# A change to a kernel

A Trainium2 kernel in raw Bass. Each change is traced through the code before it is run; then its result is given, and at the end why.

## The inputs

From the reference program:

~~~python
D_MODEL = 2048
BATCH = 1
SEQ = 256
DEPTH = 1
LRU_WIDTH = 2560
LRU_HEADS = 20
LRU_HEAD_DIM = LRU_WIDTH // LRU_HEADS
LRU_CONV = 4
LRU_CONV_LEFT = 2
LRU_C = 8.0
CONV_WIDTH = 2048
CONV_GROUPS = 16
SHORT_CONV = 3
SHORT_CONV_LEFT = 1
D_FF = 4 * D_MODEL
ALPHA = float((2 * DEPTH) ** 0.25)
BETA = float((8 * DEPTH) ** -0.25)
LN_EPS = 1e-5
SPLIT_SIZES = (LRU_WIDTH, CONV_WIDTH, CONV_WIDTH, CONV_WIDTH, D_MODEL, D_MODEL)
SPLIT_POINTS = tuple(int(v) for v in np.cumsum(SPLIT_SIZES)[:-1])
IN_COLS = int(sum(SPLIT_SIZES))
_first_inputs = first_inputs
_narrow_inputs = first_inputs
HEAD_DIM = 64
A_HEADS = 8
A_WIDTH = A_HEADS * HEAD_DIM
DILATED_PAIRS = ((128, 1), (512, 4), (2048, 16))
B_WIDTH = 512
CONV_WIDTH_2 = 31
C_Q_HEADS = 16
C_KV_HEADS = 2
C_WIDTH = C_Q_HEADS * HEAD_DIM
C_WINDOW = 128
MIX_WIDTH = A_WIDTH + B_WIDTH + C_WIDTH
IN_WIDTH = sum(IN_WIDTHS)
D_FF_2 = -(-(8 * D_MODEL) // (3 * 256)) * 256
BLOCK = 128
EPS = 1e-6
def setup_inputs(seed=0):
    out = dict(first_inputs(seed))
    for name, value in second_inputs(seed + 1).items():
        if name != "x":
            out[name + "_2"] = value
    return out
def setup_inputs(seed=0):
    import zlib
    import numpy as np
    out = dict(_drawn_inputs(seed))
    spreads = {}
    factors = {'mlp_b2': 8.0,
     'norm1_g_2': 8.0,
     'w_in_2': 8.0,
     'a_q_g_2': 8.0,
     'a_k_g_2': 8.0,
     'conv_w_2': 8.0,
     'conv_b_2': 200.0,
     'conv_ln_g_2': 200.0,
     'conv_ln_b_2': 200.0,
     'c_q_g_2': 8.0,
     'c_k_g_2': 8.0,
     'c_sinks_2': 21.434,
     'w_out_2': 8.0,
     'norm2_g_2': 8.0,
     'w_gate_2': 8.0,
     'w_up_2': 8.0,
     'w_down_2': 8.0}
    for name, (base, spread) in spreads.items():
        noise = np.random.default_rng([zlib.crc32(name.encode()), seed]).standard_normal(out[name].shape)
        drawn = base * np.exp(spread * noise) if base else spread * noise
        out[name] = __import__('jax').numpy.asarray(drawn.astype(out[name].dtype))
    for name, factor in factors.items():
        out[name] = (out[name] * factor).astype(out[name].dtype)
    return out
~~~

## The kernel

This version passes the check below. Parts that the changes do not touch are left out, as marked.

~~~python
from contextlib import ExitStack
import numpy as np
import concourse.bass as bass
from concourse import mybir
P = 128
S = 256
D = 2048
LRU_W, LRU_HEADS = 2560, 20
CONV_W = 2048
D_FF = 4 * D
D_FF2 = 5632
A_HEADS, C_HEADS, C_KV, HD = 8, 16, 2, 64
# ... lines 13 to 18 left out
N8, N10 = 8 * P, 10 * P
RING = 4
# ... lines 21 to 43 left out
class Steps:
    def __init__(self, eng, sem):
        self.eng, self.sem, self.base, self.n = eng, sem, 0, 0
    def done(self, ins):
        ins.then_inc(self.sem, 1)
        self.n += 1
        return self.n
    def need(self, n=None):
        self.eng.wait_ge(self.sem, self.base + (self.n if n is None else n))
    def enter(self, i, per):
        self.before, self.per = self.base + self.n, per
        self.base, self.n = self.before + i * per, 0
# ... lines 56 to 60 left out
def ds(a, n):
    return slice(a, a + n) if isinstance(a, int) else bass.ds(a, n)
def build(nc, x_in, prm_in, const_in, w8, w10, out):
    with ExitStack() as ctx:
# ... lines 65 to 68 left out
        w_raw = sb("w_raw", [P, RING, N10])
# ... lines 70 to 74 left out
        def in_turn(name, size, *phases):
            made = [region(*tensors) for tensors in phases]
            sb(name, [P, size])
            return made
# ... lines 79 to 83 left out
        (series, _, b3), (hh,), (mx, x_res), (t_raw,), (tlo, thi, q_acc), (res, bconv, probs, probs_t, vt), (_, squares2), (_, f_acc, xs_hi) = in_turn(
# ... lines 85 to 89 left out
            [("t_raw", [P, 2, 3 * 512], F32)],
            [("tlo", [P, 2, 3 * 512], F32R), ("thi", [P, 2, 3 * 512], F32R),
# ... lines 92 to 99 left out
        (v32,), (m32,), (squares,), (mixc,), (ff,) = in_turn(
# ... lines 101 to 105 left out
            [("ff", [P, 8, 2 * S], F32R)])
        (gates, aa, tt), (vv,), (zz,), (zt, ff_last), (bug, hsq, hnb, cqt, ckt, aqt), (x2,) = in_turn(
# ... lines 108 to 116 left out
            [("x2", [P, KT, 2 * S], F32R)])
# ... lines 118 to 127 left out
        (half, padded), (f_q,), (s_sum, zs_hi) = in_turn(
# ... lines 129 to 131 left out
            [("s_sum", [P, 4, 3, P], F32), ("zs_hi", [P, 4, P], F32R)])
        s_hi_of, s_lo_of = w_hi[:, :, N8:N10], w_lo[:, :, N8:N10]
        pairs = hid[:, :, :, :].rearrange("p a (g e) (h t) -> p (a g) e h t", e=2, h=2)
# ... lines 135 to 159 left out
        GA = ctx.enter_context(nc.psum_tensor("ps_a", [P, SN, 512], F32))
        GB = ctx.enter_context(nc.psum_tensor("ps_b", [P, SN, 512], F32))
# ... lines 162 to 167 left out
        pe_piece = sem("pe_piece")
# ... lines 169 to 193 left out
        ff_made, ff_hi, ff_lo, res_seed = sem("ff_made"), sem("ff_hi"), sem("ff_lo"), sem("res_seed")
# ... lines 195 to 210 left out
        t1_made, t_made, t_hi, t_lo, t_used = (sem(n) for n in ("t1_made", "t_made", "t_hi", "t_lo", "t_used"))
        hid_relu, s_made, s_hi, s_lo = sem("hid_relu"), sem("s_made"), sem("s_hi"), sem("s_lo")
# ... lines 213 to 232 left out
        def sums_of(nn):
            return GA[:, 2 * nn:2 * nn + 2, :]
        def down_sums_of(nn):
            return GA[:, 2 * (nn % 2):2 * (nn % 2) + 2, :]
        def as_features(banks):
            return banks.rearrange("p b (j s) -> p (b j) s", j=2)
        def sums_of_ff(g):
            if g == 2:
                return lambda n: (zs_hi[:, n, :], zs_lo[:, n, :])
            return lambda n: (s_hi_of[:, n, g * P:g * P + P], s_lo_of[:, n, g * P:g * P + P])
        def sums_of_x2(g):
            return lambda n: (ys_hi[:, n, :], ys_lo[:, n, :]) if g == 4 else (xs_hi[:, n, g, :], xs_lo[:, n, g, :])
        def product_operands(src, summed, k, g, r0, main, mixed, hi, lo):
            def tile(k, t):
                return src[:, k, t * P:t * P + P], src[:, k, S + t * P:S + t * P + P]
            def piece(r, h):
                return w_hi[:, r, 512 * h:512 * h + 512], w_lo[:, r, 512 * h:512 * h + 512]
            def mixed_piece(n):
                return hi[:, g, 512 * n:512 * n + 512], lo[:, g, 512 * n:512 * n + 512]
            return dict(m1=(mixed[:, 0, :], tile(k, 0), piece(r0, 0)),
                        m2=(main[:, 0, :], tile(k + 1, 0), piece(r0, 1)),
                        m3=(main[:, 2, :], summed(3), piece(r0 + 1, 1)),
                        m4=(main[:, 1, :], tile(k + 1, 1), mixed_piece(2)),
                        m5=(mixed[:, 1, :], summed(0), piece(r0 + 1, 0)),
                        m6=(mixed[:, 2, :], summed(1), mixed_piece(0)),
                        m7=(mixed[:, 3, :], summed(2), mixed_piece(1)))
# ... lines 259 to 274 left out
        def _(sp):
            def quad(q, src, at, width):
                for r in range(RING):
                    sp.wait_ge(lo_even if r % 2 == 0 else lo_odd, 2 * q - 1 + r // 2)
                    sp.dma_start(w_raw[:, r, 0:width], src[ds(at + r, 1), :, :].rearrange("a p n -> (a p) n")
                                 ).then_inc(raw_in[r], 16)
            for b in range(8):
# ... lines 282 to 284 left out
                sp.dma_start(w_raw[:, b % 4, 0:N8], w8[b, :, :]).then_inc(raw_in[b % 4], 16)
# ... lines 286 to 305 left out
            def four(q, pieces):
                for r, at in enumerate(pieces):
                    sp.wait_ge(lo_even if r % 2 == 0 else lo_odd, 2 * q - 1 + r // 2)
                    sp.dma_start(w_raw[:, r, 0:N8], w8[at, :, :]).then_inc(raw_in[r], 16)
            def again(s):
                sp.dma_start(x_res[:, s % 2, :, :], x_in[:, SN * s:SN * s + SN, :]).then_inc(x_back[s], 16)
            sp.wait_ge(pe_piece, 4 * 62)
# ... lines 313 to 319 left out
            def listed(q, at, pieces):
                for r, piece in enumerate(pieces):
                    sp.wait_ge(lo_even if r % 2 == 0 else lo_odd, 2 * q - 1 + r // 2)
                    sp.dma_start(w_raw[:, r, 0:N8], w8[ds(at + piece, 1), :, :].rearrange("a p n -> (a p) n")
# ... lines 324 to 378 left out
        def _(pe):
# ... lines 380 to 388 left out
            def strip(q, e, group, src, kt, need, per=8, gates_of=None, gates_in=None, nout=SN, free=None,
                      free_bank=None, r0=0, ks=None, at=0, turns=True, by_pairs=False, opened=False):
                tiles = [(k, j) for k in ks or range(kt) for j in range(nout)]
                main = per if gates_of is None else per - 2
                if free is not None:
                    free()
                pieces = [tiles[first:first + main] for first in range(0, len(tiles), main)]
                def slot(p):
                    return q + (p + r0) // 4, (p + r0) % 4
                def high(p, needed, begins, by_bank=False):
# ... lines 399 to 401 left out
                    for o, (k, j) in sorted(order, key=lambda o: o[1][1]) if by_bank else order:
# ... lines 403 to 406 left out
                        last = nc.tensor.matmul(group[:, j, :], w_hi[:, r, o * P:o * P + P], moving(src, at + k),
                                                start=begins and k == 0 and not opened,
                                                stop=not begins and k == kt - 1)
                    return last
                def low(p, needed, begins):
                    piece, r = slot(p)
                    lo_ready(piece, r)
                    for o, (k, j) in enumerate(pieces[p]):
                        if j == 0:
                            needed(k)
                        last = nc.tensor.matmul(group[:, j, 0:S], w_lo[:, r, o * P:o * P + P],
                                                moving(src, at + k)[:, 0:S],
                                                start=begins and k == 0 and not opened, stop=not begins and k == kt - 1)
                    return last
                if not by_pairs:
                    for p in range(len(pieces)):
# ... lines 423 to 430 left out
                        last.then_inc(pe_piece, 1)
                    return
                for p in range(0, len(pieces), 2):
                    if p % 4 == 0:
                        high(p, need, True)
                        high(p + 1, need, True)
                        low(p, nothing, False).then_inc(pe_piece, 1)
                        low(p + 1, nothing, False).then_inc(pe_piece, 1)
                    else:
                        low(p, need, True)
                        low(p + 1, need, True)
                        high(p, nothing, False).then_inc(pe_piece, 1)
                        high(p + 1, nothing, False).then_inc(pe_piece, 1)
# ... lines 444 to 465 left out
            def three(s, q, e, odd):
                main, other = (GA, GB) if odd else (GB, GA)
                strip(q, e, main, xx, KT, nothing, per=10, gates_of=s, gates_in=other, free=out_before(e))
                strip(q + 2, e + 1, other, xx, KT, nothing, free_bank=lambda j: pe.wait_ge(gate_out, 8 * s - 3 + j))
                strip(q + 4, e + 2, main, xx, KT, nothing, free=out_before(e + 2))
# ... lines 471 to 488 left out
            def token_pieces(pieces, banks, src, kt, need, apart=None, begun=False):
# ... lines 490 to 494 left out
                for o, ((k, to, at, n), t, r, ends) in enumerate(in_turn):
                    if to == 0 and t == 0:
                        need(k)
                    hi, lo = w_hi[:, r, at:at + n], w_lo[:, r, at:at + n]
                    x_hi, x_lo = src[:, k, t * P:t * P + P], src[:, k, S + t * P:S + t * P + P]
                    dst = banks[:, t, to:to + n]
                    nc.tensor.matmul(dst, x_hi, hi, start=k == 0 and not begun, stop=False)
                    nc.tensor.matmul(dst, x_hi, lo, start=False, stop=False)
                    last = nc.tensor.matmul(dst, x_lo, hi, start=False, stop=k == kt - 1)
                    if t == 1 and ends:
                        last.then_inc(pe_piece, 1)
# ... lines 506 to 525 left out
            def keep_busy(passes, bank):
                for _ in range(passes):
                    nc.tensor.matmul(bank, zero[:, 0:1].to_broadcast([P, P]), zero[:, 0:1].to_broadcast([P, 2 * S]),
# ... lines 529 to 577 left out
            def turn_normed(n, b):
# ... lines 579 to 585 left out
                for t, made in enumerate((norm_tok0[n], norm_tok1[n])):
                    pe.wait_ge(made, b + 1)
# ... lines 588 to 604 left out
            def column_sum(tile, done, bank):
                nc.tensor.matmul(bank, ones[:, :], tile, start=True, stop=True).then_inc(done, 1)
# ... lines 607 to 619 left out
                if b >= 2:
                    pe.wait_ge(seed_kept, b - 1)
                for j in range(SN):
                    for t in range(2):
                        last = nc.tensor.transpose(W2_BANKS[b % 2][:, t, j * P:j * P + P],
                                                   res[:, SN * b + j, t * P:t * P + P], ident)
                last.then_inc(seed_turned, 1)
            def plain_pieces(q, r, src, k, bank, first, last):
                piece_ready(q, r)
                for n in range(2):
                    cols = slice(512 * n, 512 * n + 512)
                    hi, lo = w_hi[:, r, cols], w_lo[:, r, cols]
                    for t in range(2):
# ... lines 633 to 639 stand in the diff
            def up_strip(q, e, free):
                strip(q, e, GB, xx, KT, nothing, free=free)
            def product(operands, begins, ends):
                bank, (a_hi, a_lo), (b_hi, b_lo) = operands
# ... lines 644 to 656 stand in the diff
                    ready()
                product(m["m6"], begins, ends)
# ... lines 659 to 665 stand in the diff
                piece_ready(q, 1)
                product(m["m3"], True, False)
                pe.wait_ge(t_hi, done + 1)
                pe.wait_ge(t_lo, done + 1)
                product(m["m4"], True, False)
                first_two()
                product(m["m1"], True, False).then_inc(pe_piece, 1)
                product(m["m5"], True, False).then_inc(pe_piece, 1)
                last_two()
                product(m["m6"], True, False)
                product(m["m7"], True, False).then_inc(t_used, 1)
            def grouped(i, pair, q):
                n, buf = 2 * i + pair, 1 - pair
                need = need_ff(2 * i)
                need(0)
                pe.wait_ge(acc_out, 2 * n)
                pe.wait_ge(s_hi, i + 1)
                pe.wait_ge(s_lo, i + 1)
                seven_main_first(3 * n - 3, q, product_operands(ff, sums_of_ff(0), 0, buf, 0, GA, GB, thi, tlo),
                                 lambda: pe.wait_ge(up_first, n),
# ... lines 686 to 694 stand in the diff
                        if c == 0 and begin is not None:
                            begin(nn)
                        pieces = [(q + c, 2 * nn + h, two_tiles(4 * c + 2 * h)) for h in range(2)]
                        if apart is not None and (c, nn) == (1, 1):
                            token_pieces(pieces, banks(nn), src, 8, need, apart)
                            continue
                        for _, r, runs in pieces:
                            if beside is not None:
                                beside(c, r)
                            token_pieces([(q + c, r, runs)], banks(nn), src, 8, need)
            def seeds_beside(c, r):
                at = ((0, 2), (0, 3), (1, 1), (1, 2))
                if (c, r) in at:
# ... lines 708 to 719 left out
            in_order(80, sums_of, ff, need_ff(0), beside=seeds_beside)
# ... lines 721 to 728 left out
            in_order(134, lambda nn: W2_BANKS[nn], ff_last, need_ff(14))
            in_order(136, sums_of, ff_last, nothing, begin=lambda nn: pe.wait_ge(acc_out, 27 + nn), apart=z_half)
# ... lines 731 to 740 left out
            def rms_beside(n, at, need, ready, src, bank):
                def need_and_sum(k):
                    need(k)
                    if k == at:
                        ready()
                        pe.wait_ge(sq_summed, n - 1)
                        column_sum(src[:, 0, :], nvar[n], bank)
# ... lines 748 to 754 left out
            def turn_heads(x):
                pe.wait_ge(head_norm, x + 1)
                for j in range(SN if x else 1):
                    for t in range(2):
                        bank = 2 * (x % 2 == 0) + j // 2
                        last = nc.tensor.transpose(GB[:, bank, (j % 2) * S + t * P:(j % 2) * S + t * P + P],
# ... lines 761 to 846 left out
            def narrow_piece(m, banks, p):
# ... lines 848 to 863 left out
                                            mix_tile(k)[:, 0:S], start=False, stop=k == 3 and j % 2 == 1)
                last.then_inc(pe_piece, 1)
            for m, (s, p) in enumerate(MIX_PIECES, MIX_AT):
                beside(m)
                if p == 4:
                    pe.wait_ge(*((head_kept, 5) if s == 0 else (v_kept, 2)))
                narrow_piece(m, GB[:, 2 - 2 * s:4 - 2 * s, :], p)
            strip(157, E_MIX + 2, GA, mix_tile, KT, nothing, free=lambda: pe.wait_ge(mix_lo, 12))
            strip(159, E_MIX + 3, GB, mix_tile, KT, nothing, free=out_before(E_MIX + 3))
            def need_n2(k):
                if k % 4 == 0:
                    pe.wait_ge(xx_hi, 4 * XX_N2 + k // 4 + 1)
                    pe.wait_ge(xx_lo, 4 * XX_N2 + k // 4 + 1)
# ... lines 877 to 883 stand in the diff
                    for t in range(2):
                        last = nc.tensor.transpose(banks[:, j // 2, (j % 2) * S + t * P:(j % 2) * S + t * P + P],
                                                   by_halves[:, 1, t, j * P:j * P + P], ident)
                last.then_inc(ff_turned, 1)
            def ff_kept(i):
                pe.wait_ge(ff_hi, 17 + i)
                pe.wait_ge(ff_lo, 17 + i)
            def x2_seven(g, place, count, n, buf, q, r0, ready=None, opens=False):
                seven_products(place == 0, place == count - 1, n + place, q, r0,
                               product_operands(x2, sums_of_x2(g), 2 * SUMMED_PAIRS[g], buf, r0, GB, GA, f_hi, f_lo), ready, opens)
            def first_gate_up(q, n):
                both(q, 0, 0, GB, (every, every))
                turn_product(0, GA[:, 2:4, :])
# ... lines 897 to 905 left out
            def gate_up(i, q, n, buf):
                pe.wait_ge(acc_out, 4 * i + 28)
                x2_seven(4, 0, 5, n, buf, q, 0, lambda: pe.wait_ge(acc_out, 4 * i + 29), True)
                both(q, 2, 1, GB, (none, (False, True)))
                x2_seven(0, 1, 5, n, 1 - buf, q + 1, 0)
                x2_seven(1, 2, 5, n, buf, q + 1, 2)
                both(q + 2, 0, 4, GB)
                x2_seven(2, 3, 5, n, 1 - buf, q + 2, 2)
                x2_seven(3, 4, 5, n, buf, q + 3, 0)
                both(q + 3, 2, 7, GB)
            def down(i, q, b):
                for nn in range(4):
                    if nn < 2:
                        pe.wait_ge(q_kept, 2 * i + 25 + nn)
                    else:
# ... lines 921 to 927 stand in the diff
            for p in range(8):
                if p % 2 == 0:
                    need_n2(2 * p)
                if p == 7:
                    pe.wait_ge(strip_out, outs(E_FF2))
                    pe.wait_ge(sq_summed, 2)
                    token_sums(squares2)
                both(161 + p // 2, 2 * (p % 2), p, GA, (every, every) if p == 0 else (none, none))
            pe.wait_ge(tok_root, 2)
            first_gate_up(165, 39)
            down(1, 169, 0)
            with pe.Fori(0, 4) as c:
                for k in range(2):
# ... lines 941 to 957 left out
            for j in range(3):
# ... lines 959 to 964 left out
                strip(225 + j // 2, e, psum[1 - j % 2], ff, 4, nothing, r0=2 * (j % 2), opened=True)
            pe.wait_ge(strip_out, outs(E_FF2 + 2))
            open_sums(3, GA)
            for r in (2, 3):
                hi_ready(226, r)
                lo_ready(226, r)
                for j in range(SN):
                    for k in (2 * r - 4, 2 * r - 3):
                        cols = slice((k % 2 * SN + j) * P, (k % 2 * SN + j) * P + P)
                        x_hi, x_lo = ff[:, k, 0:S], ff[:, k, S:2 * S]
                        nc.tensor.matmul(GA[:, j, 0:S], w_hi[:, r, cols], x_hi, start=False, stop=False)
                        nc.tensor.matmul(GA[:, j, 0:S], w_hi[:, r, cols], x_lo, start=False, stop=False)
# ... lines 977 to 980 left out
        def _(act):
            def split(q, r, width=N8):
                act.wait_ge(raw_in[r], 16 * q + 16)
                if not (isinstance(q, int) and q == 0):
                    act.wait_ge(pe_piece, 4 * q + r - 3)
                act.activation(w_hi[:, r, 0:width], w_raw[:, r, 0:width], ACT.Copy).then_inc(hi_done, 1)
            def splits(q, width=N8, slots=range(RING)):
                for r in slots:
                    split(q, r, width)
            def halves(e, pieces, group, nout=SN):
                act.wait_ge(pe_piece, pieces)
                if not (isinstance(e, int) and e == 0):
                    act.wait_ge(strip_out, outs(e))
                act.activation(half[:, 0:nout, :], group[:, 0:nout, S:2 * S], ACT.Copy).then_inc(half_out, 1)
            def hi_of(dst, src, made, n, done):
                act.wait_ge(made, n)
                act.activation(dst, src, ACT.Copy).then_inc(done, 1)
            for b in range(8):
                act.wait_ge(x_loaded[b], 16)
                act.activation(xx[:, 2 * b:2 * b + 2, 0:S], zz[:, 2 * b:2 * b + 2, :], ACT.Copy).then_inc(x_high, 1)
                split(b // 4, b % 4)
# ... lines 1002 to 1009 left out
            split(4, 3, N10)
# ... lines 1011 to 1016 left out
            def three(s, q, e, odd, conv, wide):
                main, other = (GA, GB) if odd else (GB, GA)
                for g in range(8):
                    if g < 7:
                        split(q + 1 + g // 4, g % 4, N10 if g < 4 else N8)
                    if g == 0:
                        act.wait_ge(h_lo, s)
                    act.wait_ge(pe_piece, 4 * q + g + 1)
# ... lines 1025 to 1029 left out
                split(q + 2, 3)
                halves(e, 4 * q + 8, main)
                split(q + 3, 0)
                of_r(aa, s, ACT.Exp, 0)
                split(q + 3, 1)
                of_r(aa, s, ACT.Exp, 1).then_inc(a_ready, 1)
                split(q + 3, 2)
                of_r(tt, s, ACT.Tanh, 0)
                split(q + 3, 3)
                of_r(tt, s, ACT.Tanh, 1).then_inc(tanh_ready, 1)
                split(q + 4, 0)
# ... lines 1041 to 1045 left out
                split(q + 4, 1)
# ... lines 1047 to 1050 left out
                split(q + 5, 0)
# ... lines 1052 to 1056 left out
                halves(e + 2, 4 * q + 24, main)
                split(q + 6, 3, wide)
# ... lines 1059 to 1070 left out
            def gate(q, banks, which):
                act.wait_ge(pe_piece, 4 * q + 8)
# ... lines 1073 to 1086 left out
            for r in range(RING):
                split(35, r)
# ... lines 1089 to 1103 left out
            for b in range(3):
                split(65, b)
                m_hi_of(b)
            split(65, 3)
# ... lines 1108 to 1113 left out
            def keep_sums(s):
                act.wait_ge(pe_piece, 4 * (68 + 2 * s))
# ... lines 1116 to 1140 left out
            def high(n, first, end):
                if n == 0:
                    return act.activation(xx[:, first:end, 0:S], res[:, first:end, :], ACT.Copy)
                for k in range(first, end):
# ... lines 1145 to 1156 left out
            def first_blocks(n, q):
# ... lines 1158 to 1168 left out
                if n == 0:
                    split(q, 2)
# ... lines 1171 to 1173 left out
                split(q, 3)
# ... lines 1175 to 1181 left out
                split(q + 1, 3)
# ... lines 1183 to 1189 left out
            def rms_root(n, bank):
                act.wait_ge(nvar[n], 1)
                act.activation(rms[:, :], bank, ACT.Sqrt, scale=1.0 / D, bias=eps[:, 1:2]).then_inc(nsd[n], 1)
# ... lines 1193 to 1198 left out
                    normalise(0, 1)
            first_blocks(0, 74)
            def keep_seed(b):
                act.wait_ge(seed_turned, b + 1)
                act.activation(zt[:, :, b, :], W2_BANKS[b % 2], ACT.Copy).then_inc(seed_kept, 1)
            def split_group(n, q, r0):
                split(q, r0)
                act.wait_ge(t1_made, n + 1)
                split(q, r0 + 1)
            def t_high(n, buf, hi=thi, raw=t_raw):
                hi_of(hi[:, buf, :], raw[:, buf, :], t_made, n + 1, t_hi)
            def ff_high(dst, i, k):
                hi_of(dst[:, 4 * k:4 * k + 4, 0:S], hid[:, k, :, :], ff_made, 2 * i + k + 1, ff_hi)
# ... lines 1212 to 1218 stand in the diff
                act.wait_ge(pe_piece, 4 * q + 8)
# ... lines 1220 to 1225 stand in the diff
                    last = act.activation(hid[:, k, j, :], hid[:, k, j, :], ACT.Relu,
                                          bias=prm[:, ds(COL["b1"] + 4 * k + j + 8 * i, 1)])
                last.then_inc(hid_relu, 1)
# ... lines 1229 to 1243 stand in the diff
            def mlp(i, between=None):
                q = 8 * i + 80
                group_end(q, i + 1, 0, 6 * i - 3, 1)
                if between is not None:
                    between()
                splits(q + 3)
                strip_end(q + 2, E_MLP + 2 * i + 3, None, 6 * i, 0)
                group_end(q + 4, i + 1, 1, 6 * i, 0)
            splits(76)
            halves(E_MLP, 4 * 74 + 8, GB)
            splits(77)
            squared(0, 0)
            splits(78)
# ... lines 1257 to 1265 left out
            split(81, 2)
            keep_seed(1)
            split(81, 3)
            split(82, 0)
            keep_seed(2)
            split(82, 1)
# ... lines 1272 to 1285 left out
            mlp(6, lambda: ff_high(ff_last, 7, 0))
            ff_high(ff_last, 7, 1)
# ... lines 1288 to 1297 left out
            split(138, 2)
            first_blocks(1, 138)
            for b in range(4):
                res_square(2, b)
                split(140, b)
            halves(E_IN2, 4 * 140, GB)
            splits(141)
            split(142, 0)
# ... lines 1306 to 1336 left out
            def head_squares(x):
                act.wait_ge(pe_piece, 4 * Q0 + HEADS_END[x])
# ... lines 1339 to 1351 left out
            def keep_values(end, tiles, banks):
                act.wait_ge(pe_piece, 4 * Q0 + end)
# ... lines 1354 to 1395 left out
            def next_inputs(b):
                act.wait_ge(strip_out, outs(E_MIX + b + 1))
                gained_hi(x2, b, "n2_g")
                res_square(3, b)
            for m in range(MIX_END):
# ... lines 1401 to 1403 left out
                split(Q0 + (m + 3) // 4, (m + 3) % 4)
                beside(m)
            split(157, 3)
# ... lines 1407 to 1412 left out
            split(159, 3)
            split(160, 0)
# ... lines 1415 to 1418 left out
            split(161, 3)
# ... lines 1420 to 1428 left out
            def ff_high_of(i, b, banks):
                hi_of(ff[:, 4 * b:4 * b + 4, 0:S], as_features(banks), ff_turned, i + 1, ff_hi)
            def raw_x2(to, first, tiles):
                for j in range(tiles):
                    k = first + j
# ... lines 1434 to 1436 left out
            def two_sevens_high(q, n, buf):
                splits(q, N8, (0, 1))
                split_group(n, q, 2)
                t_high(n, buf, f_hi, f_raw)
                split_group(n + 1, q + 1, 0)
                t_high(n + 1, 1 - buf, f_hi, f_raw)
                splits(q + 1, N8, (2, 3))
            def first_sevens_high(q, n, buf):
                split_group(n, q, 0)
                t_high(n, buf, f_hi, f_raw)
                splits(q, N8, (2, 3))
                split_group(n + 1, q + 1, 0)
                t_high(n + 1, 1 - buf, f_hi, f_raw)
                split_group(n + 2, q + 1, 2)
                t_high(n + 2, buf, f_hi, f_raw)
# ... lines 1452 to 1469 left out
            act.wait_ge(s_made, 8)
# ... lines 1471 to 1475 left out
            act.wait_ge(pe_piece, 4 * 165)
            act.wait_ge(rms_ready, 2)
            silu(GA[:, 0:2, :])
            act.wait_ge(t1_made, 40)
            split(165, 3)
            t_high(39, 0, f_hi, f_raw)
            split_group(40, 166, 0)
            ff_high_of(0, 0, GA[:, 2:4, :])
            t_high(40, 1, f_hi, f_raw)
# ... lines 1485 to 1499 left out
        def _(dve):
            own = Steps(dve, dve_step)
            def lo(q, r, width=N8):
                dve.wait_ge(hi_done, 4 * q + r + 1)
                if not (isinstance(q, int) and q == 0):
                    dve.wait_ge(pe_piece, 4 * q + r - 3)
                dve.tensor_tensor(w_lo[:, r, 0:width], w_raw[:, r, 0:width], w_hi[:, r, 0:width].bitcast(F32),
                                  ALU.subtract).then_inc(lo_even if r % 2 == 0 else lo_odd, 1)
            def los(q, width=N8, slots=range(RING)):
                for r in slots:
                    lo(q, r, width)
# ... lines 1511 to 1520 left out
            def lo_of(dst, src, hi, n, hi_sem, done):
                dve.wait_ge(hi_sem, n)
                dve.tensor_tensor(dst, src, hi.bitcast(F32), ALU.subtract).then_inc(done, 1)
# ... lines 1524 to 1552 left out
            for odd in (13, 11, 9, 7, 5, 3, 1):
# ... lines 1554 to 1556 left out
                own.done(dve.tensor_scalar(poly, poly, 1.0 / odd, None, ALU.add))
# ... lines 1558 to 1592 left out
            def times(e, group, dst, vg=True, between=None):
# ... lines 1594 to 1598 left out
                product = dve.tensor_tensor(dst, dst, half[:, :, :], ALU.mult)
                if vg:
                    product.then_inc(vg_made, 1)
                else:
                    own.done(product)
# ... lines 1604 to 1614 left out
            def three(s, q, e, odd, last_heads):
                main, other = (GA, GB) if odd else (GB, GA)
# ... lines 1617 to 1638 left out
                if last_heads:
                    times(e, main, v32[:, 0:4, :])
                else:
                    own.need()
                    total(e, main, padded[:, :, 2:2 + S])
# ... lines 1644 to 1689 left out
                if last_heads:
                    times(e + 2, main, v32[:, 8:12, :], between=hh_low)
                    low(27)
                else:
                    times(e + 2, main, padded[:, :, 2:2 + S], vg=False, between=hh_low)
# ... lines 1695 to 1698 left out
            with dve.Fori(0, 2) as i:
                own.enter(i, 2 * (4 + 15 + 10 + 1 + 12))
# ... lines 1701 to 1709 left out
            def gated(q, banks, which, half):
                dve.wait_ge(pe_piece, 4 * q + 8)
# ... lines 1712 to 1733 left out
            def m_lo_of(b):
                hi = mx[:, 4 * b:4 * b + 4, 0:S]
                if b < 3:
                    lo_of(mx[:, 4 * b:4 * b + 4, S:2 * S], m32[:, 4 * b:4 * b + 4, :], hi, b + 1, m_hi, m_lo)
                else:
                    dve.wait_ge(m_hi, 4)
                    dve.scalar_tensor_tensor(mx[:, 12:16, S:2 * S], turned, 1.0 / ALPHA, hi.bitcast(F32),
# ... lines 1741 to 1770 left out
            def low(n, first, end):
                if n == 0:
                    return dve.tensor_tensor(xx[:, first:end, S:2 * S], res[:, first:end, :], xx[:, first:end, 0:S].bitcast(F32),
                                             ALU.subtract)
                for k in range(first, end):
# ... lines 1776 to 1830 left out
                los(2 * b + 70, N8, range(RING) if b < 2 else (0, 1))
            dve.wait_ge(z_half, 1)
            strip_stats(3, 0, GA[:, 2, :])
            all_stats(0, 0)
            first_tokens(0)
            dve.wait_ge(pe_piece, 4 * 74)
            strip_stats(3, 1, GA[:, 3, :])
            all_stats(0, 1)
            first_blocks(0, 74)
            def add_tokens(n, banks, t, count):
                blocks = slice(0, 2) if t is None else t
                dve.tensor_tensor(zt[:, blocks, n, :], banks[:, blocks, :], zt[:, blocks, n, :], ALU.add
                                  ).then_inc(acc_out, 1)
# ... lines 1844 to 1858 stand in the diff
                dve.tensor_tensor(made[:, 512:1536].rearrange("p (h c) -> p h c", h=2),
                                  even.rearrange("p (h c) -> p h c", h=2),
                                  made[:, 0:512].unsqueeze(1).to_broadcast([P, 2, 512]), ALU.subtract).then_inc(t_made, 1)
            def t_low(n, buf, lo_to=tlo, raw=t_raw, hi=thi):
                lo_of(lo_to[:, buf, :], raw[:, buf, :], hi[:, buf, :], n + 1, t_hi, t_lo)
            def summed_strip(e, k, group):
                dve.wait_ge(half_out, e + 1)
                dve.tensor_tensor(hid[:, k, :, :], group[:, :, 0:S], half[:, :, :], ALU.add).then_inc(strip_out, 1)
            def ff_low(dst, i, k):
                lo_of(dst[:, 4 * k:4 * k + 4, S:2 * S], hid[:, k, :, :], dst[:, 4 * k:4 * k + 4, 0:S],
                      2 * i + k + 1, ff_hi, ff_lo)
            def strip_end(q, i, k, n, count, buf):
# ... lines 1871 to 1895 stand in the diff
            def activation_sums(h, sums):
                one, two, three_, four = (sums[:, n, :, :] for n in range(4))
                own.done(dve.tensor_tensor(one, h[:, :, 0, 1, :], h[:, :, 1, 1, :], ALU.add))
                own.need()
                own.done(dve.tensor_tensor(two, one, h[:, :, 0, 0, :], ALU.subtract))
                own.need()
                own.done(dve.tensor_tensor(three_, h[:, :, 0, 1, :], h[:, :, 0, 0, :], ALU.subtract))
# ... lines 1903 to 1909 stand in the diff
                lo(q + 1, 1)
                dve.wait_ge(s_hi, i + 1)
                dve.tensor_tensor(s_lo_of.rearrange("p s (g t) -> p s g t", g=2), s_sum[:, :, 0:2, :],
                                  s_hi_of.rearrange("p s (g t) -> p s g t", g=2).bitcast(F32), ALU.subtract)
                dve.tensor_tensor(zs_lo[:, :, :], s_sum[:, :, 2, :], zs_hi[:, :, :].bitcast(F32), ALU.subtract).then_inc(s_lo, 1)
                los(q + 1, N8, (2, 3))
            def combine_two(q):
                own.done(dve.tensor_tensor(q[:, 2, :], q[:, 0, :], q[:, 2, :], ALU.add))
            def combine_three(q):
                own.need()
                own.done(dve.tensor_tensor(q[:, 3, :], q[:, 2, :], q[:, 3, :], ALU.add))
            def combine_even(q, zt, pair):
                own.need()
# ... lines 1923 to 1957 left out
            lo(82, 0)
            dve.wait_ge(seed_kept, 1)
            add_sums(0, 0, 4 * 81 + 2)
            los(82, N8, (1, 2))
            dve.wait_ge(seed_kept, 2)
            add_sums(0, 1, 4 * 82)
            lo(82, 3)
            los(83)
            dve.wait_ge(seed_kept, 4)
            strip_end(82, 1, 1, 0, 1, 0)
            dve.wait_ge(q_zero, 1)
            group_end(84, 1, 0, 0, 0)
# ... lines 1970 to 1976 stand in the diff
                own.leave(5)
            def first_pair():
                ff_low(ff_last, 7, 0)
                own.done(combined(q_acc[:, 0, :, :], zt, 0, 24, 26))
                own.need()
            mlp(6, first_pair)
            ff_low(ff_last, 7, 1)
            def summed(n):
                dve.wait_ge(acc_out, 29 + n)
                for t in range(2):
                    strip_stats(n, t, zt[:, t, n, :])
            def add_last(n, t, pieces):
                dve.wait_ge(*((z_half, 2) if t == 0 else (pe_piece, pieces)))
# ... lines 1990 to 2045 left out
            def taps(first, last):
                for n in range(first, last):
# ... lines 2048 to 2142 left out
            def mixed_in(b, banks):
                tiles = res[:, 4 * b:4 * b + 4, :]
                dve.wait_ge(pe_piece, 4 * Q0 + MIX_END - 1 + b)
# ... lines 2146 to 2149 left out
                gained_lo(x2, b, 4 * XX_N2, "n2_g")
# ... lines 2151 to 2171 left out
            gained_lo(x2, 2, 4 * XX_N2, "n2_g")
# ... lines 2173 to 2176 left out
            gained_lo(x2, 3, 4 * XX_N2, "n2_g")
            def t_sums(n, buf, q, r0):
                return two_sums(n, q, r0, buf, f_raw)
            def t_rest(buf, r0, second):
                two_more(r0, buf, second, f_raw)
            def t_lows(n, buf):
                t_low(n, buf, f_lo, f_raw, f_hi)
# ... lines 2184 to 2210 left out
            def add_down(nn, pieces):
                dve.wait_ge(pe_piece, pieces)
                dve.tensor_tensor(f_acc[:, :, nn, :], down_sums_of(nn), f_acc[:, :, nn, :], ALU.add).then_inc(acc_out, 1)
            def product(i, up):
                dve.wait_ge(gate_act, i + 1)
                for t in range(2):
                    last = dve.scalar_tensor_tensor(by_halves[:, 1, t, :], up[:, t, :], tok_r[:, t, 0:1], by_halves[:, 0, t, :],
                                                    ALU.mult, ALU.mult)
                last.then_inc(ff_made, 1)
            def ff_low_of(i, b, banks):
                lo_of(ff[:, 4 * b:4 * b + 4, S:2 * S], as_features(banks), ff[:, 4 * b:4 * b + 4, 0:S], 17 + i, ff_hi, ff_lo)
            def rest(i, q, n, buf, b):
# ... lines 2223 to 2230 left out
                dve.wait_ge(pe_piece, 4 * q + 16)
# ... lines 2232 to 2237 left out
                product(i, by_halves[:, 1, :, :])
# ... lines 2239 to 2250 left out
            x2_sums(3, f_q[:, 0, :].rearrange("p (e s) -> p e s", e=2), ys_raw[:, :, :].unsqueeze(2)).then_inc(s_made, 1)
# ... lines 2252 to 2259 left out
            two_more(2, 0, two_sums(39, 165, 2, 0, f_raw), f_raw)
            lo(165, 2)
            dve.wait_ge(rms_ready, 2)
            product(0, GA[:, 2:4, :])
            two_sums(40, 166, 0, 1, f_raw)
            lo(165, 3)
            t_low(39, 0, f_lo, f_raw, f_hi)
            two_more(0, 1, None, f_raw)
            ff_low_of(0, 0, GA[:, 2:4, :])
            los(166, N8, (0, 1))
            t_low(40, 1, f_lo, f_raw, f_hi)
# ... lines 2271 to 2273 left out
            with dve.Fori(0, 4) as c:
                own.enter(c, 18)
# ... lines 2276 to 2336 left out
def lay_out(a):
# ... lines 2338 to 2343 left out
    for s in range(1, 6):
        main = tiles_of(strip(w_lru, s) if s < 5 else strip(w_b, 0)).reshape(8, 8, P, P)
        heads = slice(4 * (s - 1), 4 * s)
        gate_tiles = np.stack([a["lru_w_a"][:, heads], a["lru_w_x"][:, heads]], 2)
        pairs = gate_tiles.transpose(1, 0, 2, 3, 4).reshape(8, 2, P, P)
        s10.append(pieces10(np.concatenate([main, pairs], 1).reshape(-1, P, P)))
# ... lines 2350 to 2409 left out
~~~

## The check

Each version is built for the chip and then run in the instruction-level simulator with its race detector on. The run must end, and the outputs must be finite and agree with the reference within bounds. A version can fail by a data race, a semaphore race, a deadlock, NaN or inf, wrong values, a read of memory that it has not written, or a refusal by the build. The simulator fills memory that was never written with NaN and refuses most reads of bytes that still belong to an earlier tile.

## Change 1, to the kernel above

~~~diff
--- before.py
+++ after.py
@@ -633,7 +633,7 @@
                         x_hi, x_lo = src[:, k + n, t * P:t * P + P], src[:, k + n, S + t * P:S + t * P + P]
                         nc.tensor.matmul(bank[:, t, :], x_hi, hi, start=first[t] and n == 0, stop=False)
                         nc.tensor.matmul(bank[:, t, :], x_hi, lo, start=False, stop=False)
-                        done = nc.tensor.matmul(bank[:, t, :], x_lo, hi, start=False, stop=last and n == 1)
+                        done = nc.tensor.matmul(bank[:, t, :], x_lo, hi, start=False, stop=last[t] and n == 1)
                 done.then_inc(pe_piece, 1)
             def two_tiles(k):
                 return [(k, 0, 0, 512), (k + 1, 0, 512, 512)]
@@ -644,13 +644,13 @@
                 nc.tensor.matmul(bank, a_hi, b_hi, start=begins, stop=False)
                 nc.tensor.matmul(bank, a_hi, b_lo, start=False, stop=False)
                 return nc.tensor.matmul(bank, a_lo, b_hi, start=False, stop=ends)
-            def seven_products(begins, ends, done, q, r0, m, ready=None, opens=False):
+            def seven_products(begins, ends, done, q, r0, m, ready=None, opens=False, closes=False):
                 piece_ready(q, r0)
                 product(m["m1"], begins, ends)
-                product(m["m2"], opens, False).then_inc(pe_piece, 1)
+                product(m["m2"], opens, closes).then_inc(pe_piece, 1)
                 piece_ready(q, r0 + 1)
                 product(m["m5"], begins, ends)
-                product(m["m3"], opens, False).then_inc(pe_piece, 1)
+                product(m["m3"], opens, closes).then_inc(pe_piece, 1)
                 pe.wait_ge(t_hi, done + 1)
                 pe.wait_ge(t_lo, done + 1)
                 if ready is not None:
@@ -659,7 +659,7 @@
                 last = product(m["m7"], begins, ends)
                 if ends:
                     last.then_inc(q_out, 1)
-                product(m["m4"], opens, False).then_inc(t_used, 1)
+                product(m["m4"], opens, closes).then_inc(t_used, 1)
             def seven_main_first(done, q, m, first_two, last_two):
                 piece_ready(q, 0)
                 product(m["m2"], True, False)
@@ -686,9 +686,10 @@
                                  lambda: pe.wait_ge(strip_out, outs(E_MLP + 2 * i + 3 + pair)))
                 seven_products(False, False, 3 * n - 2, q, 2, product_operands(ff, sums_of_ff(1), 2, 1 - buf, 2, GA, GB, thi, tlo))
                 need(4)
-                seven_products(False, True, 3 * n - 1, q + 1, 0, product_operands(ff, sums_of_ff(2), 4, buf, 0, GA, GB, thi, tlo))
                 for nn in range(2):
-                    plain_pieces(q + 1, 2 + nn, ff, 6, sums_of(nn), (False, nn == 1), True)
+                    plain_pieces(q + 1, nn, ff, 4, sums_of(nn), (False, nn == 1), (False, nn == 1))
+                seven_products(False, True, 3 * n - 1, q + 1, 2, product_operands(ff, sums_of_ff(2), 6, buf, 2, GA, GB, thi, tlo),
+                               closes=True)
             def in_order(q, banks, src, need, begin=None, beside=None, apart=None):
                 for c in range(2):
                     for nn in range(2):
@@ -877,7 +878,7 @@
             every, none = (True, True), (False, False)
             def both(q, r, p, main, first=(none, none)):
                 for h in range(2):
-                    plain_pieces(q, r + h, x2, 2 * p, main[:, 2 * h:2 * h + 2, :], first[h], p == 7)
+                    plain_pieces(q, r + h, x2, 2 * p, main[:, 2 * h:2 * h + 2, :], first[h], every if p == 7 else none)
             def turn_product(i, banks):
                 pe.wait_ge(ff_made, 17 + i)
                 for j in range(SN):
@@ -921,7 +922,7 @@
                         pe.wait_ge(acc_out, 4 * i + 28 + nn)
                     for h in range(2):
                         plain_pieces(q + nn // 2, 2 * (nn % 2) + h, ff, 4 * b + 2 * h, down_sums_of(nn),
-                                     every if h == 0 else none, h == 1)
+                                     every if h == 0 else none, every if h else none)
                     if nn == 1:
                         turn_product(i, GB[:, 0:2, :])
             pe.wait_ge(strip_out, outs(E_FF2 - 1))
@@ -1212,7 +1213,6 @@
             def strip_end(q, e, sums, n, buf):
                 split_group(n, q + 2, 0)
                 t_high(n, buf)
-                t_high(n + 1, 1 - buf)
                 split(q + 2, 2)
                 if sums is not None:
                     act.wait_ge(s_lo, sums + 1)
@@ -1220,6 +1220,9 @@
                 act.wait_ge(strip_out, outs(e))
                 act.activation(half[:, 0:2, :], GB[:, 0:2, S:2 * S], ACT.Copy).then_inc(half_first, 1)
                 act.activation(half[:, 2:4, :], GB[:, 2:4, S:2 * S], ACT.Copy).then_inc(half_out, 1)
+                act.wait_ge(t1_made, n + 2)
+                split(q + 2, 3)
+                t_high(n + 1, 1 - buf)
             def squared(i, k):
                 act.wait_ge(strip_out, outs(E_MLP + 2 * i + k + 1))
                 for j in range(SN):
@@ -1229,15 +1232,16 @@
                 act.wait_ge(hid_relu, 2 * i + k + 1)
                 act.activation(hid[:, k, :, :], hid[:, k, :, :], ACT.Square).then_inc(ff_made, 1)
             def group_end(q, i, k, n, buf):
-                split(q, 3)
-                split_group(n + 2, q + 1, 0)
+                splits(q + 1, N8, (0, 1))
+                split_group(n + 2, q + 1, 2)
                 t_high(n + 2, buf)
-                splits(q + 1, N8, (2, 3))
                 squared(i, k)
                 splits(q + 2)
             def next_inputs_of(i):
-                for k in range(2):
-                    ff_high(ff, i, k)
+                ff_high(ff, i, 0)
+                if not (isinstance(i, int) and i == 0):
+                    act.wait_ge(t_used, 6 * i - 3)
+                ff_high(ff, i, 1)
                 act.wait_ge(s_made, i + 1)
                 act.activation(s_hi_of.rearrange("p s (g t) -> p s g t", g=2), s_sum[:, :, 0:2, :], ACT.Copy)
                 act.activation(zs_hi[:, :, :], s_sum[:, :, 2, :], ACT.Copy).then_inc(s_hi, 1)
@@ -1844,15 +1848,20 @@
             def add_sums(pair, nn, pieces):
                 dve.wait_ge(pe_piece, pieces)
                 add_tokens(2 * pair + nn, sums_of(nn), None, None)
-            def two_sums(n, q, r0, buf, raw=t_raw):
-                even, odd, made = w_raw[:, r0, 0:N8], w_raw[:, r0 + 1, 0:N8], raw[:, buf, :]
+            def first_sum(q, r0):
+                even, odd = w_raw[:, r0, 0:N8], w_raw[:, r0 + 1, 0:N8]
                 dve.wait_ge(raw_in[r0], 16 * q + 16)
                 dve.wait_ge(raw_in[r0 + 1], 16 * q + 16)
                 dve.tensor_tensor(odd[:, 0:512], even[:, 0:512], odd[:, 0:512], ALU.add).then_inc(t1_made, 1)
+            def second_sum(n, r0, buf, raw=t_raw):
+                odd, made = w_raw[:, r0 + 1, 0:N8], raw[:, buf, :]
                 if not (isinstance(n, int) and n < 2):
                     dve.wait_ge(t_used, n - 1)
                 dve.wait_ge(t1_made, n + 1)
                 return own.done(dve.tensor_tensor(made[:, 0:512], odd[:, 0:512], odd[:, 512:N8], ALU.subtract))
+            def two_sums(n, q, r0, buf, raw=t_raw):
+                first_sum(q, r0)
+                return second_sum(n, r0, buf, raw)
             def two_more(r0, buf, second, raw=t_raw):
                 even, made = w_raw[:, r0, 0:N8], raw[:, buf, :]
                 own.need(second)
@@ -1871,25 +1880,26 @@
                 two_more(0, buf, two_sums(n, q + 2, 0, buf))
                 los(q + 2, N8, (0, 1))
                 t_low(n, buf)
-                two_more(2, 1 - buf, two_sums(n + 1, q + 2, 2, 1 - buf))
-                t_low(n + 1, 1 - buf)
+                first_sum(q + 2, 2)
                 dve.wait_ge(half_first, count)
                 dve.tensor_tensor(hid[:, k, 0:2, :], GB[:, 0:2, 0:S], half[:, 0:2, :], ALU.add).then_inc(up_first, 1)
                 dve.wait_ge(half_out, E_MLP + 2 * i + k + 1)
                 dve.tensor_tensor(hid[:, k, 2:4, :], GB[:, 2:4, 0:S], half[:, 2:4, :], ALU.add).then_inc(strip_out, 1)
-                lo(q + 2, 2)
+                two_more(2, 1 - buf, second_sum(n + 1, 2, 1 - buf))
+                los(q + 2, N8, (2, 3))
+                t_low(n + 1, 1 - buf)
             def group_end(q, pair, n, done, buf):
-                lo(q, 3)
-                two_more(0, buf, two_sums(n + 2, q + 1, 0, buf))
                 los(q + 1, N8, (0, 1))
+                two_more(2, buf, two_sums(n + 2, q + 1, 2, buf))
+                los(q + 1, N8, (2, 3))
                 t_low(n + 2, buf)
-                los(q + 1, N8, (2, 3))
                 los(q + 2, N8, (0, 1))
                 dve.wait_ge(q_out, done + 1)
                 for h in range(2):
                     dve.tensor_tensor(q_acc[:, pair, 2 * h:2 * h + 2, :], GB[:, 2 * h:2 * h + 2, :],
                                       q_acc[:, pair, 2 * h:2 * h + 2, :], ALU.add).then_inc(q_kept, 1)
                 lo(q + 2, 2)
+                dve.wait_ge(t_used, n + 3)
                 add_sums(pair, 0, 4 * q + 7)
                 lo(q + 2, 3)
                 add_sums(pair, 1, 4 * q + 8)
@@ -1903,7 +1913,8 @@
                 return dve.tensor_tensor(four, h[:, :, 1, 0, :], two, ALU.subtract)
             def next_inputs_of(i, q):
                 dve.wait_ge(ff_made, 2 * i + 2)
-                activation_sums(pairs[:, 0:3, :, :, :], s_sum).then_inc(s_made, 1)
+                own.done(activation_sums(pairs[:, 0:2, :, :, :], s_sum[:, :, 0:2, :]))
+                activation_sums(pairs[:, 3:4, :, :, :], s_sum[:, :, 2:3, :]).then_inc(s_made, 1)
                 ff_low(ff, i, 0)
                 lo(q + 1, 0)
                 ff_low(ff, i, 1)
@@ -1970,7 +1981,7 @@
             next_inputs_of(1, 86)
             strip_end(86, 2, 0, 3, 2, 1)
             with dve.Fori(0, 5) as i:
-                own.enter(i, 9)
+                own.enter(i, 13)
                 mlp(i + 1)
                 next_inputs_of(i + 2, 8 * i + 94)
                 strip_end(8 * i + 94, i + 3, 0, 6 * i + 9, 2 * i + 4, 1)
~~~

### Trace

1. The hunks in order.
 - `plain_pieces`: `stop=` becomes per token half, `last[t]`.
 - `seven_products`: new `closes`, the stop flag of m2, m3 and m4 (banks of GA).
 - `grouped`: ff tiles 4,5 go plain from slots 0,1 of q+1. Tiles 6,7 become the third seven from slots 2,3.
 - `both`, `down`: tuples for `last`.
 - ACT `strip_end`: `t_high(n + 1)` moves behind the half copies, and the slot 3 split comes there from the head of `group_end`. `group_end`: sevens in slots 2,3. `next_inputs_of`: wait on t_used before the second `ff_high`.
 - DVE: `two_sums` is cut into `first_sum` and `second_sum`. `strip_end` and `group_end` are reordered, with a new t_used wait. s_sum is built in two calls. `own.enter` goes from 9 to 13.

2. Do the weights fit the swapped roles without a new layout? A plain piece nn holds tile k+n at columns 512n and feeds `sums_of(nn)`. In `product_operands`, m1 uses `tile(k, 0)` with `piece(r0, 0)` and m2 uses `tile(k + 1, 0)` with `piece(r0, 1)`, into bank 0 for m2. So r0 is the nn=0 piece with tiles k, k+1, and r0+1 is its nn=1 partner. The old code read slots 0,1 as tiles 4,5 and slots 2,3 as 6,7. The new code keeps that correspondence, so the layout fits.

3. Is a plain slot spoiled by the in-place sum? `first_sum` writes `odd[:, 0:512]` of w_raw, slot r0+1. In `group_end`, r0=2, so slot 3 is altered and slot 1 stays raw. ACT splits slot 3 through `split_group(n + 2, q + 1, 2)`, which waits for t1_made n+3. In `strip_end` the explicit wait is `n + 2`, for seven n+1. Both equal the index plus one.

4. Start and stop flags. `seven_main_first` starts GA banks 0, 2 and 1. Bank 3 is first touched by plain nn=1, t=1, whose first is `(False, True)[1]`, true. Its stop is also true on n=1, and no seven writes bank 3. Banks 0, 2 and 1 stop in m2, m3 and m4 with `closes=True`. Each bank has one opening and one close. GB still closes through `ends=True`. In `both`, p=7 gives `every`; in `down`, h=1 gives `every`, matching the old booleans. Any other caller in omitted lines is not shown.

5. Are GA sums complete when DVE reads them? Old piece 4q+7 meant plain nn=0. Now it is the increment on m2, while bank 1 still receives m4. The added line is `dve.wait_ge(t_used, n + 3)`. The seven here has index n+2, and its m4 increments t_used to n+3. For the first group n=0: t_used 3. For sums_of(1), bank 2 ends at m3 and bank 3 at the plain piece, both before m4. The Trainium skill's page on TensorE says matmuls start and complete in program order, so that wait covers them all. The suspicion closes at this wait.

6. Ff reuse. The last reader of tiles 4..7 is now m4 of the seven, which reads tile 7. Group n=2i-1 uses sevens 6i-6, 6i-5 and 6i-4, leaving t_used at 6i-3, exactly the ACT wait. At i=1 that is 3, at i=4 it is 21, at i=6 it is 33; i=0 has no earlier group. Tiles 0..3 are last read by seven n+1, before the plain pieces. ACT has passed `splits(q + 2)`, whose slot 3 waits for 4q+8, later than both. DVE's `ff_low` calls follow its t_used wait. zs_hi is rewritten after the ACT wait and zs_lo after the DVE one.

7. Activation sums. `pairs` has four entries in dimension (a g); entry 3 is tiles 6,7. Destination `s_sum[:, :, 2:3, :]` feeds zs_hi, which `sums_of_ff(2)` reads. `pairs[:, 0:2]` fills groups 0,1. Shapes are [P,2,128] and [P,1,128] on both sides. Is the first call's last result ordered before s_made? It has `own.done`, and the second call's first `own.need()` waits for the whole count, including it. Every word of s_sum is written.

8. Step count in the loop. `mlp` has two `group_end` calls with one second sum each and one `strip_end` with two: 4. The trailing `strip_end` adds 2. Each activation_sums has three inner dones, and the first call adds one: 7. The total is 13. The old sum was 4+2+3=9, equal to the old constant, so no omitted done is implied.

9. Buffers t_raw, thi, tlo. `second_sum(n + 1)` waits for t_used n, meaning seven n-1, the previous user of 1-buf, has finished. `group_end` index n+2 waits for t_used n+1, meaning seven n. ACT's t_high waits for t_made, behind these waits. In group_end and strip_end, `two_more` reads w_raw before `los(..., (2, 3))` lets SP refill it. At n=0, index 1 skips the wait and index 2 waits for 1.

10. Is there a cycle in `strip_end`? DVE does `first_sum`, which needs only raw_in, then waits for half_first. ACT has split slot 2 on pe_piece 4q+7 and copies halves on 4q+8, both from the strip. DVE raises up_first and strip_out, then second_sum with t_used n, already due from the previous group. ACT meanwhile waits for t1_made n+2, already given, splits slot 3, and takes t_made n+2. PE's seven n needs slots 0,1, t_hi n+1, t_lo n+1, up_first and strip_out, none of which needs seven n+1. No cycle.

11. Cycle in `group_end`? DVE's slots 0,1 need 4q+1 and 4q+2 from seven n. Its sum needs t_used n+1. Slots 2,3 need 4q+3 and 4q+4, given at m2 and m3 of seven n+1, before that seven's t waits. Then t_low n+3. PE's plain pieces give 4q+5 and 4q+6, and the seven gives 4q+7 and 4q+8. DVE's q_out and t_used waits depend only on operands already supplied. hi_done and lo parity order remain 0,1,2,3.

12. half shares its region with s_sum. ACT still waits for s_lo before writing half, and DVE's later s_sum writes stand behind `dve.wait_ge(ff_made, 2 * i + 2)`, which ACT raises after waiting for the strip_out of DVE's read of half. Exact offsets are omitted and unchanged.

13. Weighing: no fault emerged. The riskiest new access is DVE's GA bank 1 read after m4, closed by `dve.wait_ge(t_used, n + 3)`; next is the ff tile 7 rewrite, closed by `act.wait_ge(t_used, 6 * i - 3)`. The forecast is a pass, with residual risk in omitted callers and the builder's own checks.

Verdict before the run: it passes the check (chance of passing: 86 in 100).

### Result

The version passed the check.

## Why change 1 passed

A near version failed with a data race:

~~~text
RaceCondition: Single-core race (core 0)
WRITE(ff) without proper synchronization with prior op READ(ff) which is PE instruction #5371, but this WRITE is only synchronized with PE instructions through #5363.
Prior Instruction I-6767 :  PE Matmult out=[dt.float32@ps_a_set+512:[[2048, 128], [1, 512]]] in=[dt.float32r@tlo_set+1024:[[3072, 128], [1, 512]], dt.float32r@ff_set+3712:[[4096, 128], [1, 128]]] start_tensor_calc=False stop_tensor_calc=False tile_size=(128, 128) tile_position=(0, 0) 
[cut]
~~~

From that version to this one:

~~~diff
--- before.py
+++ after.py
@@ -1239,6 +1239,8 @@
                 splits(q + 2)
             def next_inputs_of(i):
-                for k in range(2):
-                    ff_high(ff, i, k)
+                ff_high(ff, i, 0)
+                if not (isinstance(i, int) and i == 0):
+                    act.wait_ge(t_used, 6 * i - 3)
+                ff_high(ff, i, 1)
                 act.wait_ge(s_made, i + 1)
                 act.activation(s_hi_of.rearrange("p s (g t) -> p s g t", g=2), s_sum[:, :, 0:2, :], ACT.Copy)
~~~

The weak place is reuse of ff tile 7. Before the change, tiles 6 and 7 were read last by the plain pieces, whose final `done.then_inc(pe_piece, 1)` gave 4q+8. ACT's slot-3 split in `splits(q + 2)` waits for that value, so it covered the rewrite. Now the third seven reads them. Its m3 gives 4q+8, but m6, m7 and m4 follow, and m4 reads tile 7.

`act.wait_ge(t_used, 6 * i - 3)` before `ff_high(ff, i, 1)` waits for that m4. The group is n = 2i-1, its last seven has index 6i-4, and t_used is then 6i-3.

The near version lacks only this wait. Its message names a PE read at ff_set+3712 = 7·512 + 128, which is tile 7, high half, t=1. With tlo_set+1024 and ps_a_set+512 this is m4's second matmul. It is the eighth matmul after m3's last (three in m6, three in m7, two in m4), which agrees with #5371 against #5363. The cut message does not name the writer; it is likely `ff_high(ff, i, 1)`.

The code decides the case: a semaphore value covers only reads up to the instruction that raises it. For m4, which comes after that piece count, the count used here is t_used. DVE's GA sums and `ff_low` have `dve.wait_ge(t_used, n + 3)`.

On a chip. No chip run of this version is shown, and a pass in the simulator leaves that open.

The trace in hindsight. The forecast was right. Step 6 decided it: tile 7 is last read by m4, and t_used 6i-3 is that m4; 3, 21 and 33 for i = 1, 4, 6 recount correctly. Step 13 ranked the GA read first and the ff rewrite second; the near run confirms the second as a real hazard, while no run shows the first without its wait. Step 8's 13 = 4+2+7 holds on the printed dones. Steps 4 and 12 noted omitted callers and offsets, and step 13 the builder's checks; the pass settles the builder's checks, and the callers and offsets for the simulator only.

To carry over. When a change swaps which product reads a buffer last, check that the writer's wait counts an increment at or after that product's final matmul; a piece count raised earlier in the same seven does not cover it.
